# A change to a kernel

A Trainium2 kernel in Tile. Each change is traced through the code before it is run; then its result is given, and at the end why.

## The inputs

From the reference program:

~~~python
D_MODEL = 1024
BATCH = 1
SEQ = 128
DEPTH = 1
DEC_BATCH = 1
DEC_SEQ = 512
PAST_LEN = 128
GRID_W = 64
NA_HEADS = 8
HEAD_DIM = 64
NA_WIDTH = NA_HEADS * HEAD_DIM
WIN_R = 8
WIN_C = 16
ROPE_BASE = 10000.0
DN_HEADS = 8
DN_DK = 64
DN_DV = 64
DN_QK_WIDTH = DN_HEADS * DN_DK
DN_V_WIDTH = DN_HEADS * DN_DV
DN_CONV_CH = 2 * DN_QK_WIDTH + DN_V_WIDTH
CONV_W = 5
CHUNK = 64
D_FF = 4 * D_MODEL
N_MOD = 6
EPS = 1e-6
NEG_INF = -1e30
IN_SIZES = (NA_WIDTH, NA_WIDTH, NA_WIDTH, DN_CONV_CH, 2 * DN_HEADS, 2 * DN_HEADS, DN_V_WIDTH, D_MODEL, D_MODEL)
IN_COLS = 3 * NA_WIDTH + DN_CONV_CH + 4 * DN_HEADS + DN_V_WIDTH + 2 * D_MODEL
kernel_name = 'neighbourhood_deltanet_flow_step'
_drawn_inputs = setup_inputs
def setup_inputs(seed: int = 0) -> dict:
    key = jax.random.key(seed)
    ks = jax.random.split(key, 24)
    f32 = jnp.float32
    def nrm(k, shape, s):
        return jax.random.normal(k, shape, f32) * s
    dt = jnp.exp(jax.random.uniform(ks[16], (DEPTH, 2, DN_HEADS), f32, math.log(1e-3), math.log(1e-1)))
    return {
        'x_prompt': nrm(ks[0], (BATCH, SEQ, D_MODEL), 1.0),
        'x_sample': nrm(ks[1], (DEC_BATCH, DEC_SEQ, D_MODEL), 1.0),
        'c': nrm(ks[2], (DEC_BATCH, D_MODEL), 1.0),
        'cache_na_k': nrm(ks[3], (DEC_BATCH, DEPTH, NA_HEADS, PAST_LEN, HEAD_DIM), 1.0),
        'cache_na_v': nrm(ks[4], (DEC_BATCH, DEPTH, NA_HEADS, PAST_LEN, HEAD_DIM), 1.0),
        'state_delta': nrm(ks[5], (DEC_BATCH, DEPTH, 2, DN_HEADS, DN_DK, DN_DV), DN_DK ** -0.5),
        'c_ctx': nrm(ks[6], (D_MODEL,), 1.0),
        'w_ada': nrm(ks[7], (DEPTH, D_MODEL, N_MOD * D_MODEL), 0.5 * D_MODEL ** -0.5),
        'b_ada': nrm(ks[8], (DEPTH, N_MOD * D_MODEL), 0.02),
        'norm_pre1': 1.0 + nrm(ks[9], (DEPTH, D_MODEL), 0.05),
        'norm_post1': 1.0 + nrm(ks[10], (DEPTH, D_MODEL), 0.05),
        'norm_pre2': 1.0 + nrm(ks[11], (DEPTH, D_MODEL), 0.05),
        'norm_post2': 1.0 + nrm(ks[12], (DEPTH, D_MODEL), 0.05),
        'w_in': nrm(ks[13], (DEPTH, D_MODEL, IN_COLS), D_MODEL ** -0.5),
        'conv_w': nrm(ks[14], (DEPTH, CONV_W, DN_CONV_CH), CONV_W ** -0.5),
        'a_log': jnp.log(jax.random.uniform(ks[15], (DEPTH, 2, DN_HEADS), f32, 1.0, 16.0)),
        'dt_bias': dt + jnp.log(-jnp.expm1(-dt)),
        'dn_norm': 1.0 + nrm(ks[17], (DEPTH, DN_DV), 0.05),
        'na_rpb': nrm(ks[18], (DEPTH, NA_HEADS, 2 * WIN_R - 1, 2 * WIN_C - 1), 0.02),
        'w_ao': nrm(ks[19], (DEPTH, NA_WIDTH, D_MODEL), NA_WIDTH ** -0.5),
        'w_do': nrm(ks[20], (DEPTH, DN_V_WIDTH, D_MODEL), DN_V_WIDTH ** -0.5),
        'w_out': nrm(ks[21], (DEPTH, D_MODEL, D_MODEL), D_MODEL ** -0.5),
        'w_ff1': nrm(ks[22], (DEPTH, D_MODEL, D_FF), D_MODEL ** -0.5),
        'w_ff2': nrm(ks[23], (DEPTH, D_FF, D_MODEL), D_FF ** -0.5),
    }
def setup_inputs(seed=0):
    import zlib
    import numpy as np
    out = dict(_drawn_inputs(seed))
    spreads = {}
    factors = {'norm_post1': 3.523,
     'norm_pre2': 3.638,
     'norm_post2': 4.072,
     'dn_norm': 3.936,
     'na_rpb': 200.0,
     'cache_na_k': 2.699}
    for name, (base, spread) in spreads.items():
        noise = np.random.default_rng([zlib.crc32(name.encode()), seed]).standard_normal(out[name].shape)
        drawn = base * np.exp(spread * noise) if base else spread * noise
        out[name] = __import__('jax').numpy.asarray(drawn.astype(out[name].dtype))
    for name, factor in factors.items():
        out[name] = (out[name] * factor).astype(out[name].dtype)
    return out
~~~

## The kernel

This version passes the check below. Parts that the changes do not touch are left out, as marked.

~~~python
from contextlib import ExitStack
import numpy as np
import concourse.bass as bass
import concourse.tile as tile
from concourse import mybir
from concourse._compat import with_exitstack
F32 = mybir.dt.float32
F32R = mybir.dt.float32r
BF16 = mybir.dt.bfloat16
I32 = mybir.dt.int32
AF = mybir.ActivationFunctionType
ALU = mybir.AluOpType
AX = mybir.AxisListType
PSUM = bass.MemoryType.PSUM
P = 128
D = 1024
KT = 8
T = 640
HP = 4
EPS = 1e-6
NEG = -1e30
TILES = [(0, 128), (128, 128), (256, 128), (384, 128), (512, 128)]
HALVES = [(0, 320), (320, 320)]
FILL = ("qv", "vqmqmqmqmqmqmqmgmgagagagagagagaggagggggg")
PAIRS = [(0, 0), (1, 4), (2, 3), (3, 2), (4, 1)]
_CW = {}
# ... lines 27 to 29 left out
    same = (p[:, None] // 64) == (p[None, :] // 64)
# ... lines 31 to 54 left out
    res = []
    for i, parts in enumerate(packs):
# ... lines 57 to 72 left out
    for half, pp in ((0, pos // 64), (1, pos % 64)):
# ... lines 74 to 81 left out
def body(ctx: ExitStack, tc: tile.TileContext, I, O, dbg=None):
    nc = tc.nc
    dbg = dbg or {}
    V, S, G, PE = nc.vector, nc.scalar, nc.gpsimd, nc.tensor
# ... lines 86 to 88 left out
    cpool = ctx.enter_context(tc.tile_pool(name="cpool", bufs=1))
    wpool = ctx.enter_context(tc.tile_pool(name="wpool", bufs=4))
    pp = ctx.enter_context(tc.tile_pool(name="pp", bufs=2, space=PSUM))
    def ps_mm():
        return pp.tile([P, 512], F32, tag="mm", name="ps_mm", bufs=2)
    def ps_tp():
        return pp.tile([P, 512], F32, tag="tp", name="ps_tp", bufs=2)
    def ps_tb():
        return pp.tile([P, 512], F32, tag="tb", name="ps_tb", bufs=1)
# ... lines 98 to 105 left out
    def C(n):
        i, o, w = _CW[n]
        return cst[i][:, o : o + w]
# ... lines 109 to 115 left out
    def newton_rsqrt(pool, x, n, tag, post=1.0):
        y = pool.tile([P, n], F32, tag=tag + "y", name=tag + "y")
        t = pool.tile([P, n], F32, tag=tag + "t", name=tag + "t")
        i = pool.tile([P, n], I32, tag=tag + "i", name=tag + "i")
        V.tensor_scalar(i, x.bitcast(I32), 1, None, op0=ALU.logical_shift_right)
        V.tensor_scalar(y.bitcast(I32), i, -1.0, float(0x5F3759DF), op0=ALU.mult, op1=ALU.add)
        for it in range(3):
            V.scalar_tensor_tensor(t, y, -0.5, y, op0=ALU.mult, op1=ALU.mult)
            V.tensor_tensor(t, t, x, op=ALU.mult)
            V.scalar_tensor_tensor(y, t, 1.5, y, op0=ALU.add, op1=ALU.mult)
        if post != 1.0:
            V.tensor_scalar(y, y, post, None, op0=ALU.mult)
        return y
# ... lines 129 to 131 left out
    raw3 = [None, 0]
    def load_raw(src, pool=None, tag="raw"):
        if raw3[0] and tag == "raw":
            raw3[1] += 1
            if raw3[1] % 3 == 0:
                pool, tag = (raw3[0], 1), "raw3"
        pool = pool or (rawp if tag == "raw" else (wpool, 4))
        raw = pool[0].tile([P, 1024], F32, tag=tag, name="raw", bufs=pool[1])
        with tc.issue_after(behind[0]) if behind else ExitStack():
            lastd[0] = nc.sync.dma_start(raw, src).ins
        return raw
    def split(raw, kt, n, pool=None, eng=V):
        pool = pool or wpool
        hi = pool.tile([P, 1024], F32R, tag="whi", name="whi")
        lo = pool.tile([P, 1024], F32R, tag="wlo", name="wlo")
        S.copy(hi, raw)
        eng.tensor_tensor(lo, raw, hi.bitcast(F32), op=ALU.subtract)
        return [x.rearrange("p (k n) -> p k n", k=kt) for x in (hi, lo)]
    def load_w(src, kt, n, pool=None, eng=V):
        return split(load_raw(src), kt, n, pool, eng)
    def load_tok(src, n, pool=None):
        kt = 1024 // n
        res = []
        for i in range(src.shape[-1] // 1024):
            hi, lo = load_w(src[:, i * 1024 : i * 1024 + 1024], kt, n, pool)
            res += [(hi[:, j], lo[:, j]) for j in range(kt)]
        return res
    def mm3(out, pairs):
        n = len(pairs)
        for i, (ah, al, bh, bl) in enumerate(pairs):
            PE.matmul(out, ah, bh, start=(i == 0), stop=False)
            PE.matmul(out, ah, bl, start=False, stop=False)
            PE.matmul(out, al, bh, start=False, stop=(i == n - 1))
    csl = cpool.tile([P, KT, 32], F32, tag="csl", name="csl")
    b_ada = cpool.tile([P, 48], F32, tag="b_ada", name="b_ada")
    npre = cpool.tile([P, 16], F32, tag="npre", name="npre")
    mod1 = cpool.tile([P, 2, 8, 2], F32, tag="mod1", name="mod1")
    mod2 = cpool.tile([P, 2, 8, 2], F32, tag="mod2", name="mod2")
    g_d = tc.dram_tile([2, 2, D], F32, name="g_d")
    with tc.tile_pool(name="small0", bufs=1) as sp0:
        c2 = sp0.tile([P, 16], F32, tag="c2", name="c2")
        nc.scalar.dma_start(c2, I["c2"])
        nc.scalar.dma_start(b_ada, I["b_ada_c"])
        nc.scalar.dma_start(npre, I["norm_pre_c"])
        th0 = sp0.tile([P, 16], F32, tag="th0", name="th0")
        S.activation(th0, c2, AF.Tanh, scale=0.5)
        V.memset(csl, 0.0)
# ... lines 179 to 186 stand in the diff
            PE.matmul(ps[32 * g : 32 * g + 32, :256], csl[:, k, :], raws[k // 4][:, g, :],
                      start=(k < 4), stop=(k >= 4), tile_position=(0, 32 * g))
        rows = pool.tile([P, 256], F32, tag="gth", name="adarow", bufs=3)
        S.copy(rows, ps[:, :256])
        return rows
    def ada_cols(rows, kk, dst, bcol, nsel, pool):
        pc = ps_mm()
        for i in range(2):
            PE.matmul(pc[:, 2 * i : 2 * i + 2], rows[:, i * 128 : i * 128 + 128], C("sel"), start=True, stop=True)
        V.tensor_scalar(dst[:, 0, kk], pc[:, 0:2], b_ada[:, bcol + kk : bcol + kk + 1], None, op0=ALU.add)
# ... lines 197 to 208 stand in the diff
    def gate_bcast(which, pool):
        gB = pool.tile([P, 2, D], F32, tag="gB", name="gB", bufs=1)
        for r in range(2):
            nc.scalar.dma_start(gB[:, r], g_d[which, r : r + 1, :].to_broadcast([P, D]))
        return gB
    hctx = ExitStack()
    hpool = hctx.enter_context(tc.tile_pool(name="hpool", bufs=1))
    hhi = hpool.tile([P, KT, T], F32R, tag="hhi", name="hhi")
    hlo = hpool.tile([P, KT, T], F32R, tag="hlo", name="hlo")
    gctx = ExitStack()
    gp = gctx.enter_context(tc.tile_pool(name="gp", bufs=3, side="right", reuse_waits="tile"))
    rctx = ExitStack()
    tk = rctx.enter_context(tc.tile_pool(name="tk", bufs=1))
    ba = tk.tile([P, 5, 32], F32, tag="ba", name="ba")
    kqS = tk.tile([P, 2, HP, 644], F32, tag="kqS", name="kqS")
    kt = tk.tile([P, 5, 512], F32, tag="kt", name="kt")
# ... lines 225 to 229 left out
    SX = tk.tile([P, 10, 5, 8], F32, tag="SX", name="SX")
    rq2 = tk.tile([P, 10, 8], F32, tag="rq2", name="rq2")
    z_d = tc.dram_tile([P, 5, 512], F32, name="z_d")
    qk_d = tc.dram_tile([HP, 2, P, T], F32, name="qk_d")
    v_d = tc.dram_tile([5, P, 512], F32, name="v_d")
    vs_d = tc.dram_tile([2, 5, P, 512], F32, name="vs_d")
# ... lines 236 to 238 left out
    cv = cvx.enter_context(tc.tile_pool(name="cv", bufs=1, side="right", reuse_waits="tile"))
# ... lines 240 to 245 left out
    with tc.tile_pool(name="xp", bufs=1, side="right") as xp:
# ... lines 247 to 251 left out
        with tc.manual_schedule(engines={mybir.EngineType.SP}):
# ... lines 253 to 280 left out
            for kk in range(KT + AHEAD):
# ... lines 282 to 292 left out
                for r, sl in ((0, slice(0, 128)), (1, slice(128, 640))):
                    S.activation(hhi[:, k, sl], xT[k][:, sl], AF.Identity,
                                 scale=mod1[:, 1, k, r : r + 1], bias=mod1[:, 0, k, r : r + 1])
# ... lines 296 to 298 left out
                for t in range(5):
                    a, w = TILES[t]
                    ah, al, bh, bl = hhi[:, k, a : a + w], hlo[:, k, a : a + w], zh[:, k % 2], zl[:, k % 2]
# ... lines 302 to 310 left out
    def tok_pairs(t, w):
        a, n = TILES[t]
        return [(hhi[:, k, a : a + n], hlo[:, k, a : a + n], *w[k]) for k in range(KT)]
    def feat_pairs(whi, wlo, half):
        a, w = HALVES[half]
        return [(whi[:, k], wlo[:, k], hhi[:, k, a : a + w], hlo[:, k, a : a + w]) for k in range(KT)]
# ... lines 317 to 320 left out
        ps = zps[t]
        zz = cv.tile([P, 512], F32, tag="zz", name="zz", bufs=2)
        zt = cv.tile([P, 512], F32, tag="zt", name="zt", bufs=2)
        S.activation(zt, ps, AF.Tanh, scale=0.5)
        V.scalar_tensor_tensor(zz, zt, 1.0, ps, op0=ALU.add, op1=ALU.mult)
        G.tensor_tensor(zz, zz, dnw, op=ALU.mult)
# ... lines 327 to 331 left out
    for half in range(2):
        a, w = HALVES[half]
        ps = ps_mm()
# ... lines 335 to 341 left out
    ps = ps_mm()
# ... lines 343 to 352 left out
    V.tensor_scalar(t1, t1, 1.0, None, op0=ALU.add)
# ... lines 354 to 356 left out
    S.activation(t2, t2, AF.Exp, scale=-1.0)
    V.tensor_scalar(t3, t2, 2.0, None, op0=ALU.add)
    V.reciprocal(t3, t3)
    V.tensor_tensor(t2, t2, t3, op=ALU.mult)
    V.tensor_tensor(t3, t2, t2, op=ALU.mult)
# ... lines 362 to 364 left out
        V.tensor_tensor(po, po, t3, op=ALU.mult)
        V.tensor_scalar(po, po, 2.0 / n, None, op0=ALU.add)
    V.tensor_tensor(po, po, t2, op=ALU.mult)
    V.scalar_tensor_tensor(po, t1, 0.0, po, op0=ALU.max, op1=ALU.add)
# ... lines 369 to 381 left out
    for hq in range(2):
        hs = slice(64 * hq, 64 * hq + 64)
# ... lines 384 to 412 left out
    cb = cbx.enter_context(tc.tile_pool(name="cb", bufs=1, side="right", reuse_waits="tile"))
# ... lines 414 to 425 left out
    o, _ = _CW["h0"][1:]
    halves2 = cst[1][:, o + 127 : o + 129]
    for x in range(3):
        sT = (kqS[:, 1], kqS[:, 0], vT)[x]
        pss = ps_tb() if x == 0 else None
        for hp in range(HP):
# ... lines 432 to 468 left out
        if x < 2:
            s4 = cb.tile([P, 40], F32, tag="s4", name="s4")
            V.tensor_scalar(s4, ss.rearrange("p t h -> p (t h)") if x else pss[:, :40], 4 * EPS, None, op0=ALU.add)
            rs = newton_rsqrt(cb, s4, 40, "l2", post=(0.0625 if x == 0 else 1.0)).rearrange("p (t h) -> p t h", t=5)
# ... lines 473 to 486 left out
            for par in range(2):
                sl = slice(64 * par, 64 * par + 64)
# ... lines 489 to 494 left out
    od_d = tc.dram_tile([HP, P, T], F32, name="od_d")
    o_d = tc.dram_tile([5, P, 512], F32, name="o_d")
    gt_d = tc.dram_tile([16, P, T], F32, name="gt_d")
    dctx = ExitStack()
    dpx = ExitStack()
    dp = dpx.enter_context(tc.tile_pool(name="dp", bufs=1, side="right", reuse_waits="tile"))
    dn = dctx.enter_context(tc.tile_pool(name="dn", bufs=1, reuse_waits="tile"))
    rawp[:] = [gp, 2]
    kx = tk.tile([P, 2, 640], F32, tag="xa1", name="kx")
    KQb = [[dn.tile([P, 512], F32, tag=f"KQ{d}{i}", name=f"KQ{d}{i}") for d in range(2)] for i in range(2)]
    KQb.append([kx.rearrange("p a c -> p (a c)")[:, 512 * d : 512 * d + 512] for d in range(2)])
    YZb = [[dn.tile([P, 512], F32, tag=f"YZ{d}{i}", name=f"YZ{d}{i}") for i in range(2)] for d in range(2)]
# ... lines 507 to 509 left out
    def bch(ap):
        return ap.unsqueeze(2).to_broadcast([P, 8, 64])
    def h8(ap):
        return ap.rearrange("p (h d) -> p h d", h=8)
    def tmp(name):
        return dp.tile([P, 512], F32, tag="tmp", name=name, bufs=2)
    def transpose4(src, out, ps=None):
        ps = ps_tp() if ps is None else ps
        for hp in range(HP):
            PE.transpose(ps[:, hp * 128 : hp * 128 + 128], src[:, hp * 128 : hp * 128 + 128], ident)
        S.copy(out.rearrange("p a b -> p (a b)"), ps)
    def decay(rl, neg, ps, scale=1.0):
        PE.matmul(ps, rl[0:30, 0:128], rl[0:30, 128:640], start=True, stop=False)
        PE.matmul(h8(ps), idb, negb[:, neg].unsqueeze(1).to_broadcast([P, 8, 64]), start=False, stop=True)
        Dm = tmp("Dm")
        S.activation(Dm, ps, AF.Exp, scale=scale)
        return Dm
    def hq_view(ap):
        return ap.rearrange("p (a q d) -> p q a d", a=4, q=2)
    HS = [slice(0, 64), slice(64, 128)]
    def grams(m):
        res = [ps_tp().rearrange("p (i a d) -> p i a d", i=2, a=4) for hq in range(2)]
        for hp in range(HP):
            for par in range(2):
                a = TS[m] + 64 * par
                for hq, hs in enumerate(HS):
                    PE.matmul(res[hq][HS[par], :, hp], kqS[hs, 0, hp, a : a + 64], kqS[hs, :, hp, a : a + 64], start=True, stop=True)
        return res
    QD = [slice(32 * i, 32 * i + 32) for i in range(4)]
    seen = set()
# ... lines 540 to 546 stand in the diff
            nc.gpsimd.dma_start(rls[d][6:30, 0:128], aj_d[5 * d + m].rearrange("a h t -> (a h) t"))
# ... lines 548 to 559 stand in the diff
                hc = slice(64 * h, 64 * h + 64)
                S.activation(DB[:, hc], Dm[:, hc], AF.Copy, scale=bp[:, m, 8 * d + h : 8 * d + h + 1])
            if d == 1:
                yield
                Dm = decay(rls[1], 1, ps_tb())
            if gr is None or mf != mb:
                if known:
                    gr = [gst[d][:, hq] for hq in range(2)]
                else:
                    gr = grams(m)
# ... lines 570 to 608 stand in the diff
            for qd in range(4):
                c0 = h * 64 + 32 * (qd % 2)
                PE.matmul(pg_[QD[qd], u * 32 : u * 32 + 32], U[32 * qd : 32 * qd + 16, d, c0 : c0 + 32],
                          Zp[32 * qd : 32 * qd + 16, u], start=True, stop=True, tile_position=(32 * qd, 32 * qd))
        Gm = dp.tile([P, 16, 32], F32, tag="Gm", name="Gm")
        S.copy(flat(Gm), pg_)
        yield
        pc_ = ps_tp()
        for u in range(16):
            for qd in range(4):
                PE.matmul(pc_[QD[qd], u * 32 : u * 32 + 32], Gm[QD[qd], u], Yp[QD[qd], u], start=True, stop=True,
                          tile_position=(32 * qd, 32 * qd))
        V.tensor_tensor(Yp[:, :, 16:32], Yp[:, :, 16:32], pc_.rearrange("p (u c) -> p u c", u=16)[:, :, 16:32], op=ALU.subtract)
        Zp = dp.tile([P, 16, 32], F32, tag="Zq", name="Zq")
        V.transpose(flat(Zp), flat(Yp))
        yield
        pg2 = ps_tb()
        for u in range(16):
            d, h = u // 8, u % 8
            for par in range(2):
                r1, r2 = QD[2 * par], QD[2 * par + 1]
                PE.matmul(pg2[r2, u * 32 : u * 32 + 32], U[r1, d, h * 64 + 32 : h * 64 + 64], Zp[r1, u], start=True, stop=True,
                          tile_position=(64 * par, 64 * par + 32))
        Gm = dp.tile([P, 16, 32], F32, tag="Gm", name="Gm")
        for par in range(2):
            r2 = QD[2 * par + 1]
            S.copy(flat(Gm)[r2], pg2[r2])
        yield
        pc2 = ps_tp()
        for h in range(8):
            for par in range(2):
                r1, r2 = QD[2 * par], QD[2 * par + 1]
                PE.matmul(pc2[r1, h * 32 : h * 32 + 32], Gm[r2, h], Yp[r2, h], start=True, stop=True,
# ... lines 642 to 648 stand in the diff
            S.copy(h8(YZ[1])[QD[qd], :, c0 : c0 + 32], Zp[QD[qd], 8:16])
        for par in range(2):
# ... lines 651 to 664 stand in the diff
        St = st[0]
        hv = halves(si, m)
        ts = [h[0] for h in hv]
        fx = [SX[:, si, i] for i in range(5)]
        def bhq(f, hq):
            return f[:, hq::2].unsqueeze(2).to_broadcast([P, 4, 64])
        if St is not None:
            ps = [ps_st(2 * hq).rearrange("p (i a d) -> p i a d", i=2, a=4) for hq in range(2)]
            for i in range(2):
                for hp in range(HP):
                    for d in range(2):
# ... lines 676 to 685 stand in the diff
        for h in range(8):
            hc = slice(h * 64, h * 64 + 64)
            for d in range(2):
                PE.matmul(pv[ts[d], hc], pr["YZ"][d][ts[d], hc], r[ts[d], hc], start=True, stop=True)
        if not last:
            vd = dn.tile([P, 512], F32, tag="vd", name="vd", bufs=1)
# ... lines 692 to 713 stand in the diff
            for hp in range(HP):
                for hq, hs in enumerate(HS):
                    hc = slice(128 * hp + 64 * hq, 128 * hp + 64 * hq + 64)
                    for d in range(2):
                        PE.matmul(pS[d][hs, hp], kt[ts[d], m[d], hc], vd[ts[d], hc], start=True, stop=True)
            for d in range(2):
                if St is not None:
                    V.tensor_tensor(Sn[:, d], Sn[:, d], pS[d], op=ALU.add)
                else:
                    S.copy(Sn[:, d], pS[d])
            st[0] = Sn
        o1 = ps_st(1)
        for h in range(8):
            hc = slice(h * 64, h * 64 + 64)
            for d in range(2):
                PE.matmul(o1[ts[d], hc], pr["KQD"][d][ts[d], hc], vn[ts[d], hc], start=True, stop=True)
        if not first:
            V.tensor_tensor(ot, ot, o1, op=ALU.add)
        elif St is not None:
            V.tensor_tensor(ot, qS, o1, op=ALU.add)
        else:
# ... lines 735 to 899 stand in the diff
    rctx.close()
    lctx = ExitStack()
    mctx = ExitStack()
    mb = mctx.enter_context(tc.tile_pool(name="mb", bufs=1, reuse_waits="tile"))
    brh = [None, mb.tile([P, HP, T], F32R, tag="aoh", name="aoh")][::-1]
    brl = [None, mb.tile([P, HP, T], F32R, tag="aol", name="aol")][::-1]
    dop = mb.tile([P, KT, T], F32, tag="dop", name="dop")
    mg = mctx.enter_context(tc.tile_pool(name="mg", bufs=1, reuse_waits="tile"))
    mcx = ExitStack()
    mc = mcx.enter_context(tc.tile_pool(name="mc", bufs=1, reuse_waits="tile"))
    with (
        tc.tile_pool(name="at0", bufs=2, side="right", reuse_waits="tile") as at0,
        tc.tile_pool(name="at", bufs=2, side="right", reuse_waits="tile") as at,
    ):
        def load_vw(hp):
            vw = at.tile([P, 4, 2, 256], F32, tag="vw", name="vw", bufs=1)
            for b in range(4):
                for kt in range(2):
                    nc.scalar.dma_start(vw[:, b, kt], v_rc[4 * kt : 4 * kt + 4, W0[b] : W0[b] + 32, hp * 128 : hp * 128 + 256])
# ... lines 919 to 935 left out
        for hp in range(HP):
            if hp == 2:
                vw = load_vw(2)
            qk = []
# ... lines 940 to 962 left out
            for b in range(5):
# ... lines 964 to 978 left out
                for hq, ps in enumerate(sps):
                    h = 2 * hp + hq
                    st = at.tile([P, 8], F32, tag="st", name="st", bufs=4)
                    pr = at.tile([P, 384], F32, tag="pr", name="pr", bufs=3)
# ... lines 983 to 1026 left out
        for _ in range(n):
# ... lines 1028 to 1033 left out
        for hp in range(HP):
# ... lines 1035 to 1074 left out
    with (
        octx,
        tc.tile_pool(name="woB", bufs=5, side="right", reuse_waits="tile") as woB,
        tc.tile_pool(name="my", bufs=2, reuse_waits="tile") as my,
# ... lines 1079 to 1121 left out
    fa = lctx.enter_context(tc.tile_pool(name="ffa", bufs=1, reuse_waits="tile"))
# ... lines 1123 to 1163 left out
        def prod(raw, B, ps, first=True):
# ... lines 1165 to 1176 left out
        def add(out, a, ps):
            for s in range(2):
                V.tensor_tensor(out[:, s], a[:, s], ps[s], op=ALU.add)
        def done(out, op=ALU.min):
# ... lines 1181 to 1197 left out
        G.tensor_tensor(S2, A12, S2, op=ALU.add)
# ... lines 1199 to 1206 left out
    def fsplit(hi, lo, x, eng=V, neg=False):
# ... lines 1208 to 1214 left out
        for (fh, th), x in c.items():
# ... lines 1216 to 1218 left out
        res = {"pr": fprompt(c, [fa.tile([P, 4, 128], F32R, tag="pr" + n, name="pr" + n, bufs=2) for n in "hl"])}
# ... lines 1220 to 1253 left out
        def prod(name, w, ps, dst, first=True, new=False):
# ... lines 1255 to 1276 left out
        G.tensor_tensor(T2, B21, T2, op=ALU.add)
# ... lines 1278 to 1284 left out
    tpl = tctx.enter_context(tc.tile_pool(name="tpl", bufs=1, side="right", reuse_waits="tile"))
# ... lines 1286 to 1315 left out
    with tc.tile_pool(name="fin", bufs=2, side="right", reuse_waits="tile") as fin_:
        gB2 = gate_bcast(1, fin_)
        w = {(kh, nh): split(w2_raw(7, kh, nh), 2, 512) for nh in range(2) for kh in range(2)}
        for blk in (None, (0, 0), (1, 0), (0, 1), (1, 1)):
# ... lines 1320 to 1371 left out
    a["w_ada"] = tiles(wa, KT, 256)
# ... lines 1373 to 1382 left out
    a["w_v"] = tiles(w[:, 1024:1536], KT, 256)
    qk = np.stack([w[:, 0:512].reshape(D, 4, 128), w[:, 512:1024].reshape(D, 4, 128)], 2).reshape(D, 1024)
    a["w_qk"] = tiles(qk, KT, 128)
    gt = np.stack([w[:, 3616:4640].reshape(D, 8, 128), w[:, 4640:5664].reshape(D, 8, 128)], 2).reshape(D, 2048)
    a["w_gate"] = tiles(gt, KT, 128)
# ... lines 1388 to 1392 left out
    st = i["state_delta"][0, 0]
# ... lines 1394 to 1402 left out
    kr, kc = np.arange(256) // 32, np.arange(256) % 32
    for v, (c0, w0) in enumerate(((0, 0), (16, 8), (48, 32))):
        col = c0 + qc
        cs = np.clip(col - 8, 0, 48)
# ... lines 1407 to 1418 left out
    arrays, I, O = {}, {}, {}
    for n, v in a.items():
        arrays[f"in_{n}_dram"] = v
        I[n] = nc.dram_tensor(f"in_{n}_dram", v.shape, mybir.dt.from_np(v.dtype), kind="ExternalInput").ap()
    for n, s in _OUT.items():
        O[n] = nc.dram_tensor(f"out_{n}_dram", s, F32, kind="ExternalOutput").ap()
# ... lines 1425 to 1428 left out
    kc = np.asarray(r["out_kc_dram"]).reshape(HP, 2, 64, 128).transpose(0, 1, 3, 2).reshape(1, 1, 8, 128, 64)
    vc = np.asarray(r["out_vc_dram"]).reshape(128, 8, 64).transpose(1, 0, 2).reshape(1, 1, 8, 128, 64)
    st = np.asarray(r["out_st_dram"]).reshape(2, 64, 8, 64).transpose(0, 2, 1, 3).reshape(1, 1, 2, 8, 64, 64)
# ... lines 1432 to 1438 left out
~~~

## The check

Each version is built for the chip and then run in the instruction-level simulator with its race detector on. The run must end, and the outputs must be finite and agree with the reference within bounds. A version can fail by a data race, a semaphore race, a deadlock, NaN or inf, wrong values, a read of memory that it has not written, or a refusal by the build. The simulator fills memory that was never written with NaN and refuses most reads of bytes that still belong to an earlier tile. Tile gives a tile its slot at its first write; tiles of one tag take their slots in the order in which the code first writes them, while other ready work may be reordered; a deadlock over slots is found when the kernel is built.

## Change 1, to the kernel above

~~~diff
--- before.py
+++ after.py
@@ -179,8 +179,9 @@
         V.scalar_tensor_tensor(th0, th0, 1.0, c2, op0=ALU.add, op1=ALU.mult)
         V.tensor_scalar(csl[:, :, 0:2], th0.rearrange("p (k r) -> p k r", r=2), 0.5, None, op0=ALU.mult)
     def ada_rows(c, pool):
-        raws = [load_raw(I["w_ada"][c, :, i * 1024 : i * 1024 + 1024], tag=t).rearrange("p (k n) -> p k n", k=4)
-                for i, t in enumerate(("whi", "wlo") if pool is gp else ("raw", "raw"))]
+        raws = [load_raw(I["w_ada"][c, :, i * 1024 : i * 1024 + 1024]).rearrange("p (k n) -> p k n", k=4) for i in range(2)]
+        return ada_mul(raws, pool)
+    def ada_mul(raws, pool):
         ps = ps_mm()
         for k in range(KT):
             g = k % 4
@@ -197,12 +198,9 @@
         t = pool.tile([P, 2], F32, tag="adat", name="adat", bufs=2)
         V.tensor_scalar(t, pc[:, 2:4], b_ada[:, bcol + 8 + kk : bcol + 9 + kk], 1.0, op0=ALU.add, op1=ALU.add)
         V.tensor_scalar(dst[:, 1, kk], t, npre[:, nsel * 8 + kk : nsel * 8 + kk + 1], None, op0=ALU.mult)
-    def ada_gate(rows, which, j, pool):
+    def ada_gate(rows, which, j, pool, gb, gn):
         pc = ps_mm()
         PE.matmul(pc[:2, :256], C("sel"), rows, start=True, stop=True)
-        gb, gn = [pool.tile([2, 256], F32, tag="gth", name="gbn", bufs=3) for i in range(2)]
-        for i, x in enumerate((gb, gn)):
-            nc.sync.dma_start(x, I["gate_c"][which, j, i])
         V.tensor_tensor(gb, gb, pc[:2, :256], op=ALU.add)
         V.tensor_tensor(gb, gb, gn, op=ALU.mult)
         nc.sync.dma_start(g_d[which, :, j * 256 : j * 256 + 256], gb)
@@ -540,7 +538,9 @@
     gr_d = tc.dram_tile([4, P, 1024], F32, name="gr_d")
     def prep(mf, mb, buf):
         U = dp.tile([P, 2, 512], F32, tag="U", name="U", bufs=2)
-        KQD = []
+        KQD = [KQb[buf % 3][d] for d in range(2)]
+        pr = dict(KQD=KQD)
+        prs.append(pr)
         gr = None
         for d, m in ((0, mf), (1, mb)):
             nc.gpsimd.dma_start(rls[d][0:6, 128:640], ai_d[5 * d + m].rearrange("a b h t -> (a b) (h t)"))
@@ -548,12 +548,14 @@
         gst = [dp.tile([P, 2, 2, 4, 64], F32, tag="gst", name="gst", bufs=2) for d in range(2)]
         for d, m in ((0, mf), (1, mb)):
             if m in seen:
-                nc.scalar.dma_start(gst[d].rearrange("p q i a d -> p (q i a d)"), gr_d[m - 1])
+                nc.sync.dma_start(gst[d].rearrange("p q i a d -> p (q i a d)"), gr_d[m - 1])
         yield
+        def times(out, i, D, d):
+            for hq in range(2):
+                V.tensor_tensor(hq_view(out)[:, hq], gr[hq][:, i], hq_view(D)[:, hq], op=ALU.mult)
         for d, m in ((0, mf), (1, mb)):
             known = m in seen
-            if not known:
-                seen.add(m)
+            seen.add(m)
             Dm = decay(rls[d], 2 * d, ps_tb(), 1.0 - 2 * d)
             DB = tmp("DB")
             for h in range(8):
@@ -570,39 +572,16 @@
                     if mf != mb:
                         for hq in range(2):
                             S.copy(gst[d][:, hq], gr[hq])
-                        nc.scalar.dma_start(gr_d[m - 1], gst[d].rearrange("p q i a d -> p (q i a d)"))
-            for hq in range(2):
-                V.tensor_tensor(hq_view(U[:, d])[:, hq], gr[hq][:, 0], hq_view(DB)[:, hq], op=ALU.mult)
-            kq = KQb[buf % 3][d]
-            for hq in range(2):
-                V.tensor_tensor(hq_view(kq)[:, hq], gr[hq][:, 1], hq_view(Dm)[:, hq], op=ALU.mult)
-            KQD.append(kq)
-            if d == 0:
-                yield
-        U5 = U.rearrange("p d (h b c) -> p b (d h) c", h=8, b=4)
-        Ud = dp.tile([P, 16, 16], F32, tag="Ud", name="Ud")
-        V.tensor_scalar(Ud, U5[:, 0], C("blk")[:, 0:1], None, op0=ALU.mult)
-        for b in range(1, 4):
-            V.scalar_tensor_tensor(Ud, U5[:, b], C("blk")[:, b : b + 1], Ud, op0=ALU.mult, op1=ALU.add)
-        V.tensor_tensor(Ud, Ud, C("s16").unsqueeze(1).to_broadcast([P, 16, 16]), op=ALU.mult)
-        Y = dp.tile([P, 16, 16], F32, tag="Yd", name="Yd")
-        V.tensor_copy(Y, C("i16").unsqueeze(2).to_broadcast([P, 16, 16]))
-        for q in range(15, 0, -1):
-            w = 16 - q
-            tq = dp.tile([P, 16, 16], F32, tag="tq", name="tq")
-            V.stream_shuffle(tq[:, q:, :].rearrange("p c u -> p (c u)"), Y[:, q:, :].rearrange("p c u -> p (c u)"),
-                             [q] * 16 + [16 + q] * 16)
-            V.tensor_tensor(tq[:, q:, :], tq[:, q:, :], Ud[:, :, q].unsqueeze(1).to_broadcast([P, w, 16]), op=ALU.mult)
-            V.tensor_tensor(Y[:, q:, :], Y[:, q:, :], tq[:, q:, :], op=ALU.subtract)
-        yield
-        Yp = dp.tile([P, 16, 32], F32, tag="Yp", name="Yp", bufs=2)
-        Yx = Y.rearrange("p c u -> p u c")
-        for b in range(2):
-            V.tensor_scalar(Yp[:, :, 16 * b : 16 * b + 16], Yx, C("blk2")[:, b : b + 1], None, op0=ALU.mult)
-        Zp = dp.tile([P, 16, 32], F32, tag="Zp", name="Zp")
+                        nc.sync.dma_start(gr_d[m - 1], gst[d].rearrange("p q i a d -> p (q i a d)"))
+            def rest(d=d, Dm=Dm, DB=DB):
+                times(U[:, d], 0, DB, d)
+                times(KQD[d], 1, Dm, d)
+                if d == 1:
+                    elims.append(eliminate(U, pr))
+            later(0, "post", rest)
+            yield
         flat = lambda t: t.rearrange("p u c -> p (u c)")
-        V.transpose(flat(Zp), flat(Yp))
-        yield
+        Yp, Zp = pr["Yp"], pr["Zp"]
         pg_ = ps_tb()
         for u in range(16):
             d, h = u // 8, u % 8
@@ -642,7 +621,7 @@
                           tile_position=(64 * par + 32, 64 * par))
                 PE.matmul(pc2[r2, h * 32 : h * 32 + 32], Yp[r2, 8 + h], Gm[r2, 8 + h], start=True, stop=True,
                           tile_position=(64 * par + 32, 64 * par + 32))
-        YZ = [YZb[d][buf % 2] for d in range(2)]
+        pr["YZ"] = YZ = [YZb[d][buf % 2] for d in range(2)]
         for qd in range(4):
             c0 = 32 * (qd % 2)
             V.tensor_copy(h8(YZ[0])[QD[qd], :, c0 : c0 + 32], Yp[QD[qd], 0:8])
@@ -651,14 +630,37 @@
             r1, r2 = QD[2 * par], QD[2 * par + 1]
             S.activation(h8(YZ[0])[r1, :, 32:64], pc2[r1, :256].rearrange("p (h c) -> p h c", h=8), AF.Copy, scale=-1.0)
             S.activation(h8(YZ[1])[r2, :, 0:32], pc2[r2, :256].rearrange("p (h c) -> p h c", h=8), AF.Copy, scale=-1.0)
-        prs.append(dict(YZ=YZ, KQD=KQD))
+    def eliminate(U, pr):
+        U5 = U.rearrange("p d (h b c) -> p b (d h) c", h=8, b=4)
+        Ud = dp.tile([P, 16, 16], F32, tag="Ud", name="Ud")
+        V.tensor_scalar(Ud, U5[:, 0], C("blk")[:, 0:1], None, op0=ALU.mult)
+        for b in range(1, 4):
+            V.scalar_tensor_tensor(Ud, U5[:, b], C("blk")[:, b : b + 1], Ud, op0=ALU.mult, op1=ALU.add)
+        V.tensor_tensor(Ud, Ud, C("s16").unsqueeze(1).to_broadcast([P, 16, 16]), op=ALU.mult)
+        Y = dp.tile([P, 16, 16], F32, tag="Yd", name="Yd")
+        V.tensor_copy(Y, C("i16").unsqueeze(2).to_broadcast([P, 16, 16]))
+        yield
+        for q in range(15, 0, -1):
+            w = 16 - q
+            tq = dp.tile([P, 16, 16], F32, tag="tq", name="tq")
+            V.stream_shuffle(tq[:, q:, :].rearrange("p c u -> p (c u)"), Y[:, q:, :].rearrange("p c u -> p (c u)"),
+                             [q] * 16 + [16 + q] * 16)
+            V.tensor_tensor(tq[:, q:, :], tq[:, q:, :], Ud[:, :, q].unsqueeze(1).to_broadcast([P, w, 16]), op=ALU.mult)
+            V.tensor_tensor(Y[:, q:, :], Y[:, q:, :], tq[:, q:, :], op=ALU.subtract)
+            yield
+        pr["Yp"] = Yp = dp.tile([P, 16, 32], F32, tag="Yp", name="Yp", bufs=2)
+        pr["Zp"] = Zp = dp.tile([P, 16, 32], F32, tag="Zp", name="Zp")
+        Yx = Y.rearrange("p c u -> p u c")
+        for b in range(2):
+            V.tensor_scalar(Yp[:, :, 16 * b : 16 * b + 16], Yx, C("blk2")[:, b : b + 1], None, op0=ALU.mult)
+        V.transpose(Zp.rearrange("p u c -> p (u c)"), Yp.rearrange("p u c -> p (u c)"))
     def halves(si, m):
         a = si % 2
         return [(slice(64 * a, 64 * a + 64), m[0]), (slice(64 - 64 * a, 128 - 64 * a), m[1])]
     def rhs(si, m):
         r = dn.tile([P, 512], F32, tag="r", name="r", bufs=2)
         for d, (sl, mm) in enumerate(halves(si, m)):
-            nc.gpsimd.dma_start(r[sl], vs_d[d, mm, sl])
+            nc.sync.dma_start(r[sl], vs_d[d, mm, sl])
         return r
     def step(si, n, r, st, first, last=False):
         m = PAIRS[n]
@@ -676,10 +678,18 @@
                         a = TS[m[d]] + ts[d].start
                         for hq, hs in enumerate(HS):
                             PE.matmul(ps[hq][ts[d], i, hp], kqS[hs, i, hp, a : a + 64], St[hs, d, hp], start=True, stop=True)
+            qS = dn.tile([P, 512], F32, tag="qS", name="qS", bufs=1)
+            for h in range(8):
+                hold[1] = S.activation(qS[:, 64 * h : 64 * h + 64], ps[h % 2][:, 1, h // 2], AF.Copy, scale=fx[3][:, h : h + 1]).ins
             kS = dn.tile([P, 512], F32, tag="kS", name="kS", bufs=1)
             for hq in range(2):
                 V.tensor_tensor(hq_view(kS)[:, hq], ps[hq][:, 0], bhq(fx[2], hq), op=ALU.mult)
             hold[0] = V.tensor_tensor(r, r, kS, op=ALU.subtract).ins
+        ot = dn.tile([P, 512], F32, tag="ot", name="ot", bufs=2)
+        if not first:
+            for sl, mm in hv:
+                nc.sync.dma_start(ot[sl], o_d[mm, sl])
+        if St is not None:
             yield
         pr = prs[n]
         pv = ps_st(1)
@@ -692,22 +702,14 @@
             V.tensor_tensor(h8(vd), h8(pv), bch(fx[1]), op=ALU.mult)
         vn = dn.tile([P, 512], F32, tag="vn", name="vn", bufs=1)
         V.tensor_tensor(h8(vn), h8(pv), bch(fx[0]), op=ALU.mult)
-        if St is not None:
-            qS = dn.tile([P, 512], F32, tag="qS", name="qS", bufs=1)
-            for h in range(8):
-                S.activation(qS[:, 64 * h : 64 * h + 64], ps[h % 2][:, 1, h // 2], AF.Copy, scale=fx[3][:, h : h + 1])
         if not last:
             Sn = dn.tile([P, 2, HP, 64], F32, tag="S", name="S", bufs=2)
             if St is not None:
                 for d in range(2):
                     for hp in range(HP):
                         S.activation(Sn[:, d, hp], St[:, d, hp], AF.Copy, scale=EgS[:, si, d, hp : hp + 1])
-        ot = dn.tile([P, 512], F32, tag="ot", name="ot", bufs=2)
-        if not first:
-            for sl, mm in hv:
-                nc.scalar.dma_start(ot[sl], o_d[mm, sl])
-            if St is not None:
-                hold[1] = G.tensor_tensor(ot, ot, qS, op=ALU.add).ins
+        if not first and St is not None:
+            V.tensor_tensor(ot, ot, qS, op=ALU.add)
         yield
         if not last:
             pS = [ps_st(2 * d)[:, :256].rearrange("p (a d) -> p a d", a=4) for d in range(2)]
@@ -735,165 +737,217 @@
             S.copy(ot, o1)
         if first:
             for sl, mm in hv:
-                nc.scalar.dma_start(o_d[mm, sl], ot[sl])
+                later(0, "end", lambda mm=mm, sl=sl: nc.sync.dma_start(o_d[mm, sl], ot[sl]))
         else:
-            fin.append(finish_o(ot, hv, fx[4], rq2[:, si]))
+            finish_o(ot, hv, fx[4], rq2[:, si])
     def finish_o(ot, hv, rq, rq2):
-        fz = dn.tile([P, 512], F32, tag="kS", name="fz")
-        S.activation(fz, ot, AF.Square)
-        s8 = dn.tile([P, 8], F32, tag="fs8", name="fs8", bufs=2)
-        V.tensor_reduce(s8, h8(fz), axis=AX.X, op=ALU.add)
-        V.tensor_tensor(s8, s8, rq2, op=ALU.mult)
-        V.tensor_scalar(s8, s8, EPS, None, op0=ALU.add)
-        rs = newton_rsqrt(dn, s8, 8, "fo")
-        V.tensor_tensor(rs, rs, rq, op=ALU.mult)
         zt = dn.tile([P, 512], F32, tag="fzt", name="fzt")
         for sl, mm in hv:
-            nc.scalar.dma_start(zt[sl], z_d[sl, mm])
-        G.tensor_tensor(h8(zt), h8(zt), bch(rs), op=ALU.mult)
-        V.tensor_tensor(ot, ot, zt, op=ALU.mult)
-        for _ in range(4):
-            yield
-        oT = dn.tile([P, HP, 128], F32, tag="fzt", name="oT")
-        transpose4(ot, oT)
-        for sl, mm in hv:
-            a = TILES[mm][0]
-            nc.scalar.dma_start(od_d[:, :, a + sl.start : a + sl.stop].rearrange("a p t -> p a t"), oT[:, :, sl])
-    def fill_v(c):
-        w = load_tok(I["w_v"][c], 256)
-        cs = slice(c * 256, c * 256 + 256)
-        for t in range(5):
-            ps = ps_mm()
-            mm3(ps[:, :256], tok_pairs(t, w))
-            vv = gp.tile([P, 320], F32, tag="gth", name="vv")
-            S.copy(vv[:, :256], ps[:, :256])
-            nc.gpsimd.dma_start(v_d[t, :, cs], vv[:, :256])
-            if t == 0:
-                nc.gpsimd.dma_start(O["vc"][:, cs], vv[:, :256])
-            yield
-    def fill_qk(i):
-        hp, mi = i // 2, i % 2
-        whi, wlo = load_w(I["w_qk"][i], KT, 128)
-        for half in range(2):
-            ps = ps_mm()
-            mm3(ps[:, :320], feat_pairs(whi, wlo, half))
-            vv = gp.tile([P, 320], F32, tag="gth", name="qk")
-            S.activation(vv, ps[:, :320], AF.Copy, scale=(-0.125 if mi == 0 else 1.0))
-            nc.gpsimd.dma_start(qk_d[hp, mi, :, half * 320 : half * 320 + 320], vv)
-            if mi == 1 and half == 0:
-                nc.gpsimd.dma_start(O["kc"][hp], vv[:, 0:128])
-            yield
-    def fill_gate(j):
-        whi, wlo = load_w(I["w_gate"][j], KT, 128)
-        for half in range(2):
-            th = gp.tile([P, 320], F32, tag="gth", name="gth")
-            ps = ps_mm()
-            mm3(ps[:, :320], feat_pairs(whi, wlo, half))
-            S.activation(th, ps[:, :320], AF.Tanh, scale=0.5)
-            nc.gpsimd.dma_start(gt_d[j, :, half * 320 : half * 320 + 320], th)
-            yield
-    def fill_mod(i):
-        rows = ada_rows(8 + i, gp)
-        yield lambda: ada_cols(rows, i, mod2, 24, 1, gp)
-    def fill_ada(i):
-        rows = ada_rows(16 + i, gp)
-        yield lambda: ada_gate(rows, i // 4, i % 4, gp)
-    def dense(kinds):
-        cnt = cnts
-        fns = dict(v=fill_v, q=fill_qk, g=fill_gate, m=fill_mod, a=fill_ada)
-        late = None
+            nc.sync.dma_start(zt[sl], z_d[sl, mm])
+        def squares():
+            fz = dn.tile([P, 512], F32, tag="kS", name="fz")
+            S.activation(fz, ot, AF.Square)
+            later(0, "end", lambda: norms(fz))
+        def norms(fz):
+            s8 = dn.tile([P, 8], F32, tag="fs8", name="fs8", bufs=2)
+            V.tensor_reduce(s8, h8(fz), axis=AX.X, op=ALU.add)
+            V.tensor_tensor(s8, s8, rq2, op=ALU.mult)
+            V.tensor_scalar(s8, s8, EPS, None, op0=ALU.add)
+            rs = newton_rsqrt(dn, s8, 8, "fo")
+            V.tensor_tensor(rs, rs, rq, op=ALU.mult)
+            later(1, "end", lambda: product(rs))
+        def product(rs):
+            V.tensor_tensor(h8(zt), h8(zt), bch(rs), op=ALU.mult)
+            V.tensor_tensor(ot, ot, zt, op=ALU.mult)
+            later(1, "mid", turned)
+        def turned():
+            oT = dn.tile([P, HP, 128], F32, tag="fzt", name="oT")
+            transpose4(ot, oT, ps_tb())
+            later(0, "end", lambda: store(oT))
+        def store(oT):
+            for sl, mm in hv:
+                a = TILES[mm][0]
+                nc.sync.dma_start(od_d[:, :, a + sl.start : a + sl.stop].rearrange("a p t -> p a t"), oT[:, :, sl])
+        later(1, "mid", squares)
+    class Unit:
+        def __init__(self, ch, i):
+            self.ch, self.i, self.extra = ch, i, []
+            self.src = I[dict(v="w_v", q="w_qk", g="w_gate")[ch]][i]
+        def load(self):
+            self.raw = [load_raw(self.src[:, b * 1024 : b * 1024 + 1024]) for b in range(self.src.shape[-1] // 1024)]
+        def cast(self):
+            self.w = [[wpool.tile([P, 1024], F32R, tag=t, name=t) for t in ("whi", "wlo")] for _ in self.raw]
+            for raw, (hi, lo) in zip(self.raw, self.w):
+                S.copy(hi, raw)
+        def sub(self):
+            for raw, (hi, lo) in zip(self.raw, self.w):
+                V.tensor_tensor(lo, raw, hi.bitcast(F32), op=ALU.subtract)
+            kt = 4 if self.ch == "v" else 8
+            self.w = [[x.rearrange("p (k n) -> p k n", k=kt) for x in w] for w in self.w]
+        def group(self, g):
+            if self.ch == "v":
+                return tok_pairs(g, [(w[0][:, j], w[1][:, j]) for w in self.w for j in range(4)]), 256
+            return feat_pairs(*self.w[0], g), 320
+        def out(self, g, ps, n):
+            ch, i = self.ch, self.i
+            y = gp.tile([P, 320], F32, tag="gth", name="gth")[:, :n]
+            if ch == "g":
+                S.activation(y, ps, AF.Tanh, scale=0.5)
+                to = [(gt_d[i, :, g * 320 : g * 320 + 320], n)]
+            elif ch == "v":
+                S.copy(y, ps)
+                to = [(v_d[g, :, i * 256 : i * 256 + 256], n)]
+                if g == 0:
+                    to.append((O["vc"][:, i * 256 : i * 256 + 256], n))
+            else:
+                hp, mi = i // 2, i % 2
+                S.activation(y, ps, AF.Copy, scale=(-0.125 if mi == 0 else 1.0))
+                to = [(qk_d[hp, mi, :, g * 320 : g * 320 + 320], n)]
+                if mi == 1 and g == 0:
+                    to.append((O["kc"][hp], 128))
+            for t, w in to:
+                later(0, "end", lambda t=t, w=w: nc.sync.dma_start(t, y[:, :w]))
+        def run(self):
+            for g in range(5 if self.ch == "v" else 2):
+                pairs, n = self.group(g)
+                ps = ps_mm()[:, :n]
+                for k, (ah, al, bh, bl) in enumerate(pairs):
+                    PE.matmul(ps, ah, bh, start=(k == 0), stop=False)
+                    PE.matmul(ps, ah, bl, start=False, stop=False)
+                    PE.matmul(ps, al, bh, start=False, stop=(k == KT - 1))
+                    if k == KT - 1:
+                        self.out(g, ps, n)
+                    yield 3 * n / 2400
+        def load_extra(self):
+            self.raws = [[load_raw(I["w_ada"][c, :, b * 1024 : b * 1024 + 1024], tag=t).rearrange("p (k n) -> p k n", k=4)
+                          for b, t in enumerate(("whi", "wlo"))] for _, _, c in self.extra]
+        def run_extra(self):
+            for (ch, i, c), raws in zip(self.extra, self.raws):
+                rows = ada_mul(raws, gp)
+                if ch == "m":
+                    later(1, "mid", lambda: ada_cols(rows, i, mod2, 24, 1, gp))
+                else:
+                    gn = gp.tile([2, 256], F32, tag="gth", name="gbn", bufs=3)
+                    gb = dn.tile([2, 256], F32, tag="gb", name="gb")
+                    for j, x in enumerate((gb, gn)):
+                        nc.sync.dma_start(x, I["gate_c"][i // 4, i % 4, j])
+                    later(1, "mid", lambda: ada_gate(rows, i // 4, i % 4, gp, gb, gn))
+                yield 0.9
+    def units(kinds):
+        res = []
         for ch in kinds:
-            i = cnt[ch]
-            cnt[ch] += 1
-            for new in fns[ch](i):
-                if late:
-                    late()
-                late = new
-                yield
-        if late:
-            late()
+            i = cnts[ch]
+            cnts[ch] += 1
+            if ch in "ma":
+                res[-1].extra.append((ch, i, (8 if ch == "m" else 16) + i))
+            else:
+                res.append(Unit(ch, i))
+        return res
     cnts = dict.fromkeys("vqgma", 0)
-    prs, fin = [], []
+    prs, elims, plan = [], [], {}
     hold = [None, None]
     now = [0]
-    def due(slots):
-        return tc.high_priority(offset=20000 - 200 * (now[0] + slots))
-    def ahead(slots, *gens):
-        with due(slots):
-            for g in gens:
+    def later(slots, phase, f):
+        plan.setdefault((now[0] + slots, phase), []).append(f)
+    def do(phase):
+        for f in plan.pop((now[0], phase), ()):
+            f()
+    for u in units(FILL[0]):
+        u.load()
+        u.cast()
+        u.sub()
+        for _ in u.run():
+            do("end")
+    raw3[0] = dn
+    us = units(FILL[1])
+    us[0].load()
+    us[1].load()
+    us[0].cast()
+    us[0].sub()
+    us[2].load()
+    us[0].raws = []
+    def dense():
+        for j, u in enumerate(us):
+            if j + 1 < len(us):
+                us[j + 1].load_extra()
+            if j + 3 < len(us):
+                us[j + 3].load()
+            if j + 1 < len(us):
+                us[j + 1].cast()
+                later(0, "end", us[j + 1].sub)
+            yield from u.run()
+            yield from u.run_extra()
+    E_ = mybir.EngineType
+    with tc.manual_schedule(engines={E_.PE, E_.DVE, E_.Activation, E_.SP}):
+        stream = dense()
+        def slot(*parts, elim=0, us=2.8):
+            for g in parts:
                 next(g, None)
-    for _ in dense(FILL[0]):
-        pass
-    with tc.manual_schedule(engines={mybir.EngineType.PE}):
-        units = dense(FILL[1])
-        fins = []
-        def slot(*parts):
-            for slots, g in parts:
-                ahead(slots, g)
-            fins.extend(fin)
-            fin.clear()
-            for f in fins:
-                ahead(4, f)
-            ahead(0, units)
+            do("mid")
+            t = 0
+            while t < us:
+                c = next(stream, None)
+                if c is None:
+                    break
+                t += c
+            do("end")
+            for _ in range(elim):
+                while elims and next(elims[0], 0) == 0:
+                    elims.pop(0)
+            do("post")
             now[0] += 1
+            return t > 0
         preps = [prep(*PAIRS[n], n) for n in range(5)]
         none = iter(())
-        raw3[0] = dn
-        for n in (0, 1):
-            ahead(1, preps[n])
-            for i in range(3):
-                slot(((1, 1, 8)[i], preps[n]))
-            if n == 0:
-                ahead(5, preps[n])
+        next(preps[0])
         for _ in range(3):
-            slot()
+            slot(preps[0], us=3.2)
+        next(preps[1])
         for _ in range(3):
-            slot((1, preps[0]))
+            slot(preps[1], elim=5, us=3.2)
+        slot(elim=4, us=3.2)
+        for _ in range(3):
+            slot(preps[0], elim=3)
         st = [None]
-        with due(0):
-            r = rhs(0, PAIRS[0])
+        r = rhs(0, PAIRS[0])
         for n in range(5):
             P0, P1, P2 = [preps[i] if i < 5 else none for i in (n, n + 1, n + 2)]
             s_ = step(2 * n, n, r, st, n <= 2)
             if n == 0:
-                slot((1, P0))
+                slot(P0, elim=3)
             else:
-                slot((1, s_), (1, P0))
-            ahead(2, P2)
-            ahead(6, P1)
-            slot((1, P2))
-            slot((1, s_))
-            with due(3):
-                r = rhs(2 * n + 1, PAIRS[n])
-            if n != 3:
-                slot((1, P2))
-            slot((1, s_), (8, P2))
+                slot(s_, P0, elim=1)
+            next(P2, None)
+            slot(P2, elim=2)
+            r = rhs(2 * n + 1, PAIRS[n])
+            slot(s_, elim=1)
+            slot(P2, elim=2)
+            slot(s_, P2)
             s_ = step(2 * n + 1, n, r, st, 0 < n <= 2, n == 4)
-            slot((1, s_))
-            slot((1, P1))
-            slot((1, s_))
+            slot(s_, elim=2)
+            slot(P1, elim=3)
             if n < 4:
-                with due(3):
-                    r = rhs(2 * n + 2, PAIRS[n + 1])
-            slot((1, P1))
-            slot((1, s_))
-            slot((1, P1))
+                r = rhs(2 * n + 2, PAIRS[n + 1])
+            slot(s_, elim=2)
             if n == 0:
                 so, si_ = [x.rearrange("(e k) (a q v) -> q k e a v", e=2, q=2, v=64) for x in (O["st"], I["state"])]
+                S0 = dn.tile([P, 2, HP, 64], F32, tag="S", name="S0", bufs=2)
                 for d in range(2):
                     for hq, hs in enumerate(HS):
-                        nc.scalar.dma_start(so[hq, :, d], st[0][hs, d])
-                st[0] = dn.tile([P, 2, HP, 64], F32, tag="S", name="S0", bufs=2)
+                        nc.sync.dma_start(S0[hs, d], si_[hq, :, d])
+            slot(P1, elim=2)
+            slot(s_, elim=1)
+            if n == 0:
                 for d in range(2):
                     for hq, hs in enumerate(HS):
-                        nc.scalar.dma_start(st[0][hs, d], si_[hq, :, d])
+                        nc.sync.dma_start(so[hq, :, d], st[0][hs, d])
+                st[0] = S0
+            slot(P1, elim=3)
             if n == 3:
                 dpx.close()
         raw3[0] = None
-        for _ in range(5):
-            slot()
-    for _ in units:
-        pass
+        while slot() or plan:
+            pass
     dump("od", od_d)
     behind.clear()
     dctx.close()
~~~

### Trace

1. Hunks in diff order.
 - `ada_rows`: loads use the default tag; the multiply moves to `ada_mul`.
 - `ada_gate`: `gb`, `gn` become arguments.
 - `prep`: `pr` is appended to `prs` at the first `next`; gst and `gr_d` DMAs move to sync; products move to `rest`, phase "post".
 - Elimination becomes the generator `eliminate` (Ud, Yd, tq, Yp, Zp).
 - `rhs` and `ot` loads move to sync; `qS` and `ot` are written earlier.
 - `finish_o` becomes a chain of `later` calls.
 - `Unit` replaces the fill functions (raw, whi/wlo, gth, mm); `gb` is a new dn tag.
 - The driver fixes the order of PE, DVE, Activation and SP; `S0` is loaded earlier.

2. What can hang? The four engines follow trace order, so a hang needs a tile whose first write comes while `bufs` older tiles of its tag have accesses still to be traced. Pool keeps only the `rls` DMAs here and takes no rotating slot. The tags follow one by one.

3. Prep steps: #1 loads, #2 d=0, #3 d=1 `DB`, #4 d=1 `Dm` and grams, #5 `pg_`, #6 `pc_`, #7 `pg2`, #8 `pc2`. Prep 0 takes #2-#4 in slots 1-3 and #5-#7 in slots 8-10, with #8 as `P0`. Later preps take #1-#4 as `P2`, #5-#7 as `P1`, #8 as `P0`. First `next` calls come in order 0,1,2,3,4, so `prs[n]` is prep n.

4. Is `pr["Yp"]` set before #5? `eliminate` needs 17 calls (start, 15 rounds, end). Prep 0 joins at the post of slot 3. Slots 4-6 give 15, slot 7 (`elim=4`) gives 16 and 17, then prep 1's first three. Prep 1 gets 9 in slots 8-10, 3 at `slot(P0, elim=3)`, 2 at `slot(P2, elim=2)`: 17, before its #5. Prep 2 gets 2+3+2+2+1+3=13 at n=0 and 1+2+1 at n=1, reaching 17 at the third slot, before `slot(P1)`. Preps 3 and 4 repeat that. `Yp, Zp = pr["Yp"], pr["Zp"]` finds both keys each time.

5. Single-slot elimination tags: prep 1's `Zp` is written after prep 0's #5 read its own; prep 2's at n=1, after prep 1's #5 at n=0. `Ud`, `Yd`, `tq` belong to one generator at a time, because `elims.pop(0)` precedes the next start. U is read last at #7, and prep n+2 writes its U after prep n's #7, so two suffice. `Yp` overlaps by at most two.

6. tmp, two slots. In #2, `Dm` and `DB` die in the same slot's post. In #3, `Dm` dies with the `DB` activations; `DB` waits for #4, which adds one `Dm`. Two live.

7. PSUM. `grams` takes both tp slots until post; for (0,0) it holds them through #4, and slots 1-3 have no other tp user. `turned` passes `ps_tb()`, whose one bank is always written and evacuated inside one call. An mm group may stay open across slots, plus one `pc` in "mid": two of two. ACT `qS` and DVE `kS` read the same `ps` banks; the Trainium skill's PSUM page says that even two reads there collide, but Tile serializes same-bank pairs of engines within a tensor.

8. raw: three loads are outstanding, units j+1, j+2, j+3. `if raw3[1] % 3 == 0` sends every third to raw3. Loads 1,2 (v) are raw, 3 is raw3, 4 raw after `us[0].sub()`, 5 raw, 6 raw3 after unit 1's sub. Two raw and one raw3 fit. Does `raw3[0] = None` arrive with loads left? The stream is 12.8 + 23×6.4 + 16×0.9 = 174.4 us. There are 10+55=65 slots, at least 7×3.2+58×2.8=184.8 us, so all loads are traced earlier.

9. whi, four slots: unit j's weight, extra j, extra j+1, weight j+1: four. For j=0 the v unit has two and no extra: 2+1+1=4. Is a unit run before its deferred `sub`? A unit lasts at least 6.4 us against slots of about 3.2, so "end" comes between.

10. gth, three slots: the worst slot has the last `y`, `rows` and `gn`. `y` goes at "end"; the others in the next "mid", before the stream resumes. The next unit's first `out` is eight 0.4 us pieces on, so it cannot fall in a slot that has already spent the extra's 0.9. The lambdas close over `i` and `rows`, but "qm", "gm" and "ga" give one extra per unit, so nothing rebinds them. `gb` has one user at a time.

11. Step tiles. Finishing at slot s: squares s+1, product s+2 end, turned s+3 mid, store s+3 end. The next step starts at s+1 or s+2 and the following one at s+7, so `ot` has two live. `fz` shares kS: the step's kS is finished in the part, before "mid". `zt` dies at s+2, `oT` takes fzt at s+3, the next `zt` comes at s+5 or s+6. `foy` lives s+1 to s+2.

12. r: `rhs(2n+1)` comes while r(2n) awaits its #2: two. S: `S0` is written after step 1's #2, the last read of step 0's state by `S.activation(Sn[:, d, hp], St[:, d, hp]...`; #3 only tests `St`. The `so` stores follow #3, so they send the final state, and `st[0] = S0` precedes step 2.

13. Values. `o_d` is stored at "end" of the slot of step 0's last part; step 1 loads it in the next slot, and the DRAM tile carries that dependency. `seen.add(m)` runs before prep 3 asks for 3 and 2, and both `gr_d` rows are stored at n=0. For (0,0), `gr` is reused, so the unwritten gst is never read.

14. `dpx.close()` precedes prep 4's #8, which reads Yp, Zq and Gm. No new dp tile is made there, and no printed line opens a pool before those reads. A space total cannot be formed from the printed lines; dn grows by 1 KiB for `gb`.

15. No fault found. The riskiest access is the slot-sharing `S0` load, closed by step 1's #2 coming first in the trace; next is the raw ring, closed by every third load going to raw3. What remains open is the unseen SBUF total. The forecast is a pass.

Verdict before the run: it passes the check (chance of passing: 80 in 100).

### Result

The version passed the check.

## Why change 1 passed

A near version deadlocked:

~~~text
DeadlockException: Deadlock detected!
Tile Ud_2593 (needed by I-2594, InstTensorScalarPtr from kernel.py::642) is waiting for a slot of tag 'Ud' (without tag= or offset=, a tile's tag is its name) of pool 'dp' (bufs=1); all of that tag's slots are held by Ud_2333.
If the tiles on a line above must be live at the same time, raise bufs= for their tag or give some of them another tag.
  line 1484, in kernel: with tile.TileContext(nc, schedule_with_timeline_sim=True) as tc:
~~~

From that version to this one (the hunks that bear on the fault; 4 others are left out):

~~~diff
--- before.py
+++ after.py
@@ -578,12 +578,9 @@
                 times(KQD[d], 1, Dm, d)
                 if d == 1:
-                    el = eliminate(U)
-                    pr["Yp"], pr["Zp"] = next(el)
-                    elims.append(el)
+                    elims.append(eliminate(U, pr))
             later(0, "post", rest)
             yield
         flat = lambda t: t.rearrange("p u c -> p (u c)")
-        assert pr["Yp"][1], "not yet eliminated"
-        Yp, Zp = pr["Yp"][0], pr["Zp"]
+        Yp, Zp = pr["Yp"], pr["Zp"]
         pg_ = ps_tb()
         for u in range(16):
@@ -646,5 +640,5 @@
         Y = dp.tile([P, 16, 16], F32, tag="Yd", name="Yd")
         V.tensor_copy(Y, C("i16").unsqueeze(2).to_broadcast([P, 16, 16]))
-        yield done, Zp
+        yield
         for q in range(15, 0, -1):
             w = 16 - q
@@ -906,9 +901,9 @@
         none = iter(())
         next(preps[0])
+        for _ in range(3):
+            slot(preps[0], us=3.2)
         next(preps[1])
         for _ in range(3):
-            slot(preps[0], us=3.2)
-        for _ in range(3):
-            slot(preps[1], elim=4, us=3.2)
+            slot(preps[1], elim=5, us=3.2)
         slot(elim=4, us=3.2)
         for _ in range(3):
~~~

The tightest place is the single `Ud` slot under a fixed DVE order. In this version `elims.append(eliminate(U, pr))` only queues the generator. Its first instruction, the write of `Ud`, is traced only after `elims.pop(0)` has retired the generator before it. Every round's read of the old `Ud` therefore precedes the new write.

The near version ran `next(el)` inside `rest`, and that call writes `Ud` and `Y` before its first yield. Prep 0 started so at the post of slot 3. With `elim=4`, slots 4 to 6 gave it 12 of its 15 rounds. At the post of slot 6 prep 1's `rest` wrote its own `Ud` with 3 rounds still to be traced. On DVE that write waits for a slot that only later DVE instructions can release. The message names tag `Ud`, `bufs=1`, and `Ud_2333` as the holder. It does not name the preps; 0 and 1 are likely.

The deciding rule comes from the message and the code: with one slot and an engine in manual order, the next tile's first write on that engine must be traced after the old tile's last access on that engine. Lazy start keeps this for `Ud` whatever the `elim` budgets. The budgets must still reach 17 calls before `Yp, Zp = pr["Yp"], pr["Zp"]`, which step 4's count confirms, and must not write the single `Zp` before the previous prep's #5 has read its own, which step 5 covers.

On a chip. No chip run of this version is shown, and a pass in the simulator leaves that open.

The trace in hindsight. Step 5 decided it: `elims.pop(0)` precedes the next start, so one `Ud` slot suffices. Step 4's counts hold, including the shared iteration in which an exhausted generator is popped and the next one started. Step 3 is wrong for prep 1 in one detail: it takes #1 from `next(preps[1])` and #2 to #4 in slots 4 to 6, before the loop, and not as `P2`; step 4 counts it rightly, so nothing later rests on the slip. Step 15 ranks the `S0` load as riskiest, while the near run shows how easily `Ud` breaks. The pass settles the SBUF total left open in steps 14 and 15, and that `ps_st`, whose body is left out, causes no failure in the simulator; step 14 also rested on printed lines alone for what opens after `dpx.close()`.

To carry over. When a generator's instructions are spread over slots under `tc.manual_schedule`, find where its first `next` runs: a first write to a `bufs=1` tag on an engine in manual order must be traced after the previous generator's last read of that tag on the same engine.
